# Fast-matmul FFN, first weight group: order of the SP part loads, the ScalarE and VectorE rounds, and weight sums moved into the stage boundary

A Trainium2 kernel in raw Bass, reviewed for correctness before it was run.

## The reference

~~~python
import math
import jax
import jax.numpy as jnp
from jax import lax
import numpy as np
D_MODEL = 1024
BATCH = 1
SEQ = 512
DEPTH = 2
CHUNK = 64
NORM_EPS = 1e-6
L2_EPS = 1e-6
D_FF = 2816
MACARON_WEIGHT = 0.5
DN_HEADS = 4
DN_HEAD_DIM = 128
DN_WIDTH = DN_HEADS * DN_HEAD_DIM
CONV_K = 4
SWA_Q_HEADS = 8
SWA_KV_HEADS = 2
SWA_GROUP = SWA_Q_HEADS // SWA_KV_HEADS
SWA_HEAD_DIM = 64
SWA_Q_WIDTH = SWA_Q_HEADS * SWA_HEAD_DIM
SWA_KV_WIDTH = SWA_KV_HEADS * SWA_HEAD_DIM
SWA_WINDOW = 128
WINDOW_CHUNKS = SWA_WINDOW // CHUNK
ROPE_THETA = 10000.0
MIX_SPLIT_SIZES = (DN_WIDTH, DN_WIDTH, DN_WIDTH, DN_WIDTH, DN_HEADS, DN_HEADS,
                   SWA_Q_WIDTH, SWA_KV_WIDTH, SWA_KV_WIDTH, D_MODEL, D_MODEL)
MIX_IN_WIDTH = sum(MIX_SPLIT_SIZES)
kernel_name = "hybrid_gdn_swa_macaron_block"
def rms_norm(x, gain):
    xf = x.astype(jnp.float32)
    y = xf * lax.rsqrt(jnp.mean(xf * xf, axis=-1, keepdims=True) + NORM_EPS)
    return (y * gain.astype(jnp.float32)).astype(x.dtype)
def l2_norm(x):
    return x * lax.rsqrt(jnp.sum(x * x, axis=-1, keepdims=True) + L2_EPS)
def swiglu(u, w_in, w_out):
    gate, up = jnp.split(u @ w_in, 2, axis=-1)
    return (jax.nn.silu(gate) * up) @ w_out
def causal_depthwise_conv(x, w):
    k = w.shape[0]
    s = x.shape[1]
    xp = jnp.pad(x, ((0, 0), (k - 1, 0), (0, 0)))
    return sum(xp[:, j:j + s] * w[j] for j in range(k))
def apply_rope(t, cos, sin):
    half = t.shape[-1] // 2
    tf = t.astype(jnp.float32)
    t1, t2 = tf[..., :half], tf[..., half:]
    c = cos[None, :, None, :]
    s_ = sin[None, :, None, :]
    return jnp.concatenate([t1 * c - t2 * s_, t2 * c + t1 * s_], axis=-1)
def to_chunks(t, n):
    b = t.shape[0]
    return jnp.moveaxis(t.reshape((b, n, CHUNK) + t.shape[2:]), 3, 2)
def gated_delta_rule(q, k, v, g, beta):
    b, s, h, dk = q.shape
    dv = v.shape[-1]
    n = s // CHUNK
    qc = to_chunks(q * dk ** -0.5, n)
    kc = to_chunks(k, n)
    vc = to_chunks(v, n)
    gc = jnp.cumsum(to_chunks(g, n), axis=-1)
    bc = to_chunks(beta, n)
    idx = jnp.arange(CHUNK)
    causal = idx[:, None] >= idx[None, :]
    strict = idx[:, None] > idx[None, :]
    decay = jnp.exp(jnp.where(causal, gc[..., :, None] - gc[..., None, :], -jnp.inf))
    k_beta = kc * bc[..., None]
    v_beta = vc * bc[..., None]
    lower = jnp.where(strict, jnp.einsum('bnhid,bnhjd->bnhij', k_beta, kc) * decay, 0.0)
    a_mat = jnp.eye(CHUNK, dtype=jnp.float32) + lower
    rhs = jnp.concatenate([v_beta, k_beta * jnp.exp(gc)[..., None]], axis=-1)
    sol = lax.linalg.triangular_solve(a_mat, rhs, left_side=True, lower=True, unit_diagonal=True)
    u_c, w_c = sol[..., :dv], sol[..., dv:]
    attn_qk = jnp.einsum('bnhid,bnhjd->bnhij', qc, kc) * decay
    def step(state, inp):
        q_i, k_i, u_i, w_i, g_i, a_i = inp
        v_new = u_i - jnp.einsum('bhcd,bhde->bhce', w_i, state)
        o = (jnp.einsum('bhcd,bhde->bhce', q_i * jnp.exp(g_i)[..., None], state)
             + jnp.einsum('bhij,bhje->bhie', a_i, v_new))
        g_last = g_i[..., -1]
        state = (state * jnp.exp(g_last)[..., None, None]
                 + jnp.einsum('bhcd,bhce->bhde', k_i * jnp.exp(g_last[..., None] - g_i)[..., None], v_new))
        return state, o
    xs = tuple(jnp.moveaxis(t, 1, 0) for t in (qc, kc, u_c, w_c, gc, attn_qk))
    _, o = lax.scan(step, jnp.zeros((b, h, dk, dv), jnp.float32), xs)
    o = jnp.moveaxis(jnp.moveaxis(o, 0, 1), 2, 3)
    return o.reshape(b, s, h, dv)
def deltanet_branch(q, k, v, z, beta_logit, alpha_logit, conv_w, a_log, dt_bias, out_norm):
    b, s, _ = q.shape
    qkv = jax.nn.silu(causal_depthwise_conv(jnp.concatenate([q, k, v], axis=-1), conv_w))
    qkv = qkv.astype(jnp.float32).reshape(b, s, 3, DN_HEADS, DN_HEAD_DIM)
    qh = l2_norm(qkv[:, :, 0])
    kh = l2_norm(qkv[:, :, 1])
    vh = qkv[:, :, 2]
    beta = jax.nn.sigmoid(beta_logit.astype(jnp.float32))
    g = -jnp.exp(a_log.astype(jnp.float32)) * jax.nn.softplus(
        alpha_logit.astype(jnp.float32) + dt_bias.astype(jnp.float32))
    o = gated_delta_rule(qh, kh, vh, g, beta)
    zh = z.astype(jnp.float32).reshape(b, s, DN_HEADS, DN_HEAD_DIM)
    o = rms_norm(o, out_norm) * jax.nn.silu(zh)
    return o.reshape(b, s, DN_WIDTH)
def swa_sink_branch(q, k, v, sinks, cos, sin):
    b, s, _ = q.shape
    n = s // CHUNK
    qh = apply_rope(q.reshape(b, s, SWA_Q_HEADS, SWA_HEAD_DIM), cos, sin)
    kh = apply_rope(k.reshape(b, s, SWA_KV_HEADS, SWA_HEAD_DIM), cos, sin)
    vh = v.astype(jnp.float32).reshape(b, s, SWA_KV_HEADS, SWA_HEAD_DIM)
    pad = (WINDOW_CHUNKS - 1) * CHUNK
    kp = jnp.pad(kh, ((0, 0), (pad, 0), (0, 0), (0, 0)))
    vp = jnp.pad(vh, ((0, 0), (pad, 0), (0, 0), (0, 0)))
    kb = jnp.concatenate([kp[:, j * CHUNK:j * CHUNK + s].reshape(b, n, CHUNK, SWA_KV_HEADS, SWA_HEAD_DIM)
                          for j in range(WINDOW_CHUNKS)], axis=2)
    vb = jnp.concatenate([vp[:, j * CHUNK:j * CHUNK + s].reshape(b, n, CHUNK, SWA_KV_HEADS, SWA_HEAD_DIM)
                          for j in range(WINDOW_CHUNKS)], axis=2)
    qb = qh.reshape(b, n, CHUNK, SWA_KV_HEADS, SWA_GROUP, SWA_HEAD_DIM)
    scores = jnp.einsum('bnqkgd,bnjkd->bnkgqj', qb, kb) * SWA_HEAD_DIM ** -0.5
    chunk_ids = jnp.arange(n)[:, None] - (WINDOW_CHUNKS - 1) + jnp.arange(WINDOW_CHUNKS)[None, :]
    key_valid = jnp.repeat(chunk_ids >= 0, CHUNK, axis=1)
    scores = jnp.where(key_valid[None, :, None, None, None, :], scores, -jnp.inf)
    sink = sinks.astype(jnp.float32).reshape(SWA_KV_HEADS, SWA_GROUP)[None, None, :, :, None, None]
    m = jnp.maximum(jnp.max(scores, axis=-1, keepdims=True), sink)
    p = jnp.exp(scores - m)
    probs = p / (jnp.sum(p, axis=-1, keepdims=True) + jnp.exp(sink - m))
    out = jnp.einsum('bnkgqj,bnjkd->bnqkgd', probs, vb)
    return out.reshape(b, s, SWA_Q_WIDTH)
def setup_inputs(seed: int = 0) -> dict:
    key = jax.random.key(seed)
    ks = jax.random.split(key, 24)
    f32 = jnp.float32
    def dense(k, fan_in, fan_out):
        return jax.random.normal(k, (DEPTH, fan_in, fan_out), f32) * fan_in ** -0.5
    def gain(k, n):
        return 1.0 + 0.02 * jax.random.normal(k, (DEPTH, n), f32)
    dt = jnp.exp(jax.random.uniform(ks[10], (DEPTH, DN_HEADS), f32, math.log(1e-3), math.log(1e-1)))
    return {
        "x": jax.random.normal(ks[0], (BATCH, SEQ, D_MODEL), f32),
        "ffn1_pre_norm": gain(ks[1], D_MODEL),
        "ffn1_w_in": dense(ks[2], D_MODEL, 2 * D_FF),
        "ffn1_w_out": dense(ks[3], D_FF, D_MODEL),
        "ffn1_post_norm": gain(ks[4], D_MODEL),
        "mix_pre_norm": gain(ks[5], D_MODEL),
        "mix_w_in": dense(ks[6], D_MODEL, MIX_IN_WIDTH),
        "dn_conv_w": jax.random.normal(ks[7], (DEPTH, CONV_K, 3 * DN_WIDTH), f32) * CONV_K ** -0.5,
        "dn_a_log": jnp.log(jax.random.uniform(ks[8], (DEPTH, DN_HEADS), f32, 1.0, 16.0)),
        "dn_dt_bias": dt + jnp.log(-jnp.expm1(-dt)),
        "dn_out_norm": gain(ks[9], DN_HEAD_DIM),
        "swa_sinks": jax.random.normal(ks[11], (DEPTH, SWA_Q_HEADS), f32),
        "w_branch_a": dense(ks[12], DN_WIDTH, D_MODEL),
        "w_branch_b": dense(ks[13], SWA_Q_WIDTH, D_MODEL),
        "mix_w_out": dense(ks[14], D_MODEL, D_MODEL),
        "mix_post_norm": gain(ks[15], D_MODEL),
        "ffn2_pre_norm": gain(ks[16], D_MODEL),
        "ffn2_w_in": dense(ks[17], D_MODEL, 2 * D_FF),
        "ffn2_w_out": dense(ks[18], D_FF, D_MODEL),
        "ffn2_post_norm": gain(ks[19], D_MODEL),
    }
def reference(x, ffn1_pre_norm, ffn1_w_in, ffn1_w_out, ffn1_post_norm, mix_pre_norm, mix_w_in,
              dn_conv_w, dn_a_log, dn_dt_bias, dn_out_norm, swa_sinks, w_branch_a, w_branch_b,
              mix_w_out, mix_post_norm, ffn2_pre_norm, ffn2_w_in, ffn2_w_out, ffn2_post_norm):
    s = x.shape[1]
    half = SWA_HEAD_DIM // 2
    inv_freq = ROPE_THETA ** (-jnp.arange(half, dtype=jnp.float32) / half)
    ang = jnp.arange(s, dtype=jnp.float32)[:, None] * inv_freq[None, :]
    cos, sin = jnp.cos(ang), jnp.sin(ang)
    split_points = [int(p) for p in np.cumsum(MIX_SPLIT_SIZES)[:-1]]
    for l in range(DEPTH):
        x = x + MACARON_WEIGHT * rms_norm(
            swiglu(rms_norm(x, ffn1_pre_norm[l]), ffn1_w_in[l], ffn1_w_out[l]), ffn1_post_norm[l])
        u = rms_norm(x, mix_pre_norm[l])
        (dq, dk, dv, dz, db, da, sq, sk, sv, gate_a, gate_b) = jnp.split(u @ mix_w_in[l], split_points, axis=-1)
        y_a = deltanet_branch(dq, dk, dv, dz, db, da, dn_conv_w[l], dn_a_log[l], dn_dt_bias[l],
                              dn_out_norm[l]).astype(x.dtype)
        y_b = swa_sink_branch(sq, sk, sv, swa_sinks[l], cos, sin).astype(x.dtype)
        merged = (jax.nn.sigmoid(gate_a) * (y_a @ w_branch_a[l])
                  + jax.nn.sigmoid(gate_b) * (y_b @ w_branch_b[l]))
        x = x + rms_norm(merged @ mix_w_out[l], mix_post_norm[l])
        x = x + MACARON_WEIGHT * rms_norm(
            swiglu(rms_norm(x, ffn2_pre_norm[l]), ffn2_w_in[l], ffn2_w_out[l]), ffn2_post_norm[l])
    return x
_drawn_inputs = setup_inputs
def setup_inputs(seed=0):
    import zlib
    import numpy as np
    out = dict(_drawn_inputs(seed))
    spreads = {}
    factors = {'ffn1_post_norm': 2.955,
     'dn_out_norm': 8.839,
     'swa_sinks': 8.0,
     'ffn2_pre_norm': 4.145,
     'ffn2_post_norm': 16.281,
     'mix_post_norm': 3.0}
    for name, (base, spread) in spreads.items():
        noise = np.random.default_rng([zlib.crc32(name.encode()), seed]).standard_normal(out[name].shape)
        drawn = base * np.exp(spread * noise) if base else spread * noise
        out[name] = jnp.asarray(drawn.astype(out[name].dtype))
    for name, factor in factors.items():
        out[name] = (out[name] * factor).astype(out[name].dtype)
    return out
~~~

## The kernel before

This version passed the check below.

Parts that the change does not touch are left out, as marked.

~~~python
import concourse.bass as bass
from concourse import mybir
from contextlib import ExitStack
DEPTH, SEQ, D, FF = 2, 512, 1024, 2816
P = 128
KT = D // P
FT = FF // P
TT = SEQ // P
CH = 64
NCH = SEQ // CH
H = 4
EPS = 1e-6
DK_SCALE = float(P) ** -0.5
SWA_SCALE = float(CH) ** -0.5
RING = 4
RAWS = 2
A_CHUNKS = KT // 2
B_CHUNKS = FT
M_CHUNKS = 56
LAST = 4
LAYER_CHUNKS = 2 * (A_CHUNKS + B_CHUNKS) + M_CHUNKS
CHUNK_A = (0, A_CHUNKS + B_CHUNKS + M_CHUNKS)
CHUNK_M = A_CHUNKS + B_CHUNKS
M_UNITS = 36 * 4 + 4 * 2 + 8 * 4 + 8
LAYER_UNITS = 2 * (4 * A_CHUNKS + B_CHUNKS) + M_UNITS
UNIT_A = (0, 4 * A_CHUNKS + B_CHUNKS + M_UNITS)
UNIT_M = 4 * A_CHUNKS + B_CHUNKS
FFN_TILES, M_TILES = 4, 16
LAYER_TILES = 2 * FFN_TILES + M_TILES
TILE_A = (0, FFN_TILES + M_TILES)
TILE_M = FFN_TILES
HALVES = range(16, 20)
GROUPS = FT // 2
FIRST, FINAL = 1, GROUPS - 1
UNITS = 7
FAST = FINAL * UNITS
LO_SLOTS, HI_SLOTS = 8, 5
# ... lines 38 to 40 left out
MADE = (1, 2, 4, 3)
SEED_B, KEPT_D, SEED_C, KEPT_R = range(4)
# ... lines 43 to 48 left out
G_PRE = (0, 16, 8)
C_CONV = 24
C_ONORM = 72
C_ALOG, C_DT, C_SINK = 73, 77, 81
C_BA = 85
NPAR = C_BA + 64
K_ID, K_ONE, K_TRI, K_STRICT, K_HEAD = (P * i for i in range(5))
# ... lines 56 to 58 left out
K_LEV = K_I8 + 8
LEVELS = (4, 5)
TOP = LEVELS[-1]
K_UP, K_BLK = K_LEV + 64 * len(LEVELS), K_LEV + 64 * len(LEVELS) + 64
NCONST = K_BLK + 64
SB = 16
# ... lines 65 to 119 left out
MIX_STEPS = mix_steps()
# ... lines 121 to 159 left out
USE, USES = count_uses()
# ... lines 161 to 172 left out
def trunk(nc, wstream, swstream, xin, xtin, par, gpost, consts, rope, out):
    f32, f32r = mybir.dt.float32, mybir.dt.float32r
    ALU, ACT, AX = mybir.AluOpType, mybir.ActivationFunctionType, mybir.AxisListType
    ctx = ExitStack()
    with ctx:
# ... lines 178 to 182 left out
        X_AT, HHI_AT, HLO_AT = 0, 16 * kb, 60 * kb
# ... lines 184 to 221 left out
        Z = at("Z", [P, 16, CH], 48 * kb)
        S = at("S", [P, H, P], 48 * kb)
# ... lines 224 to 231 left out
        NN = at("NN", [P, 16, P], 60 * kb)
# ... lines 233 to 247 left out
        LO_AT, HI_AT = (136, 140, 152, 156, 148, 180, 168, 172), (56, 160, 176, 164)
# ... lines 249 to 272 left out
        ps = ctx.enter_context(nc.psum_tensor("ps", [P, 8 * SEQ], f32))
        def bank(b, lo=0, n=SEQ, p0=0, p1=P):
            return ps[p0:p1, b * SEQ + lo:b * SEQ + lo + n]
        x_home = nc.dram_tensor("x_home", [P, TT, D], f32).ap()
        dg_home = nc.dram_tensor("dg_home", [P, SB * (P + 1)], f32).ap()
        sol_home = nc.dram_tensor("sol_home", [16, 8, SB, SB], f32).ap()
        def sem(name, per, grant=0):
            return Signal(ctx.enter_context(nc.semaphore(name)), per, grant)
# ... lines 281 to 393 left out
        def column_tiles(b, a):
            return bank(b, 0, 4 * CH, CH * a, CH * a + CH).rearrange("p (n c) -> p n c", c=CH)
        def of_group(signal, L, f, g):
            return signal.h, signal.at(L, f * FINAL + g)
        def of_move(i, L, f, g):
# ... lines 399 to 401 left out
        def of_part(i, L, f, g):
            return w_in[i][g % 2].h, w_in[i][g % 2].at(L, 8 * FINAL * f + 16 * ((g + 1) // 2))
        def of_unit(signal, L, f, n):
            return signal.h, signal.at(L, f * FAST + n + 1)
        def wide(v):
# ... lines 407 to 409 left out
        def operand(f, g, u):
            n = unit_no(g, u)
            return hir[f][n % HI_SLOTS], lor[f][n % LO_SLOTS][:, :, :]
        def whole(f, g, u):
            return r22[g % 2] if u == Q_C2 else lof[f][unit_no(g, u) % LO_SLOTS][:, :, :]
        def every_other(v, i, a):
# ... lines 416 to 430 left out
        def _(sp):
# ... lines 432 to 439 left out
            for k in range(2, 6):
                load_xt(k)
            sp.dma_start(prm[:, KT:], par[:, KT:]).then_inc(par_in.h, 16)
            sp.dma_start(con[:, 0:P], consts[:, 0:P]).then_inc(id_in.h, 16)
            for k in range(6, KT):
                load_xt(k)
            sp.wait_ge(split_done.h, split_done.at(0, 1))
            sp.dma_start(raw[:, 0, :], wstream[2]).then_inc(raw_ready[2].h, 16)
            for i in range(TT):
                sp.dma_start(x[:, i, :], xin[i]).then_inc(x_in[i].h, 16)
            sp.dma_start(con[:, P:NCONST], consts[:, P:NCONST]).then_inc(con_in.h, 16)
            def load(L, c, s, cols=1024):
                s = (s + 3) % RING
                sp.wait_ge(split_done.h, split_done.at(L, c + 3 - RAWS + 1))
                sp.dma_start(raw[:, s % RAWS, 0:cols], wstream[L * LAYER_CHUNKS + (c + 3)][:, 0:cols]).then_inc(raw_ready[s].h, 16)
            def load_part(L, f, g, i, to):
                sp.dma_start(to, swstream[((2 * L + f) * FINAL + g - 1) * 4 + i].rearrange("p (k c) -> p k c", c=256)) \
                  .then_inc(w_in[i][g % 2].h, 16)
            def ffn(L, f):
                c, unit = CHUNK_A[f], UNIT_A[f]
                load(L, c, c)
                for g in range(FIRST, GROUPS):
                    if g == 1:
                        sp.wait_ge(split_done.h, split_done.at(L, c + 3))
                    elif g == 2:
                        sp.wait_ge(gemm_done.h, gemm_done.at(L, unit + 8))
                    else:
                        sp.wait_ge(*of_unit(unit_done, L, f, unit_no(g, Q_A) - LO_SLOTS))
                    load_part(L, f, g, W_11, whole(f, g, Q_A))
                    if g == 1:
                        if (L, f) == (0, 0):
                            sp.wait_ge(u_lo.h, u_lo.at(0, 0))
                        else:
                            sp.wait_ge(gemm_done.h, gemm_done.at(L, unit - LAST))
                    else:
                        sp.wait_ge(*of_group(sum11, L, f, g - 1))
                        sp.wait_ge(*of_group(sum3, L, f, g - 1))
                    load_part(L, f, g, W_12, r12[:, :, :])
                    if g == 1:
                        sp.wait_ge(gemm_done.h, gemm_done.at(L, unit))
                    elif g == 2:
                        sp.wait_ge(gemm_done.h, gemm_done.at(L, unit + 16))
                        if (L, f) == (0, 0):
                            sp.wait_ge(u_whole.h, u_whole.at(0, 1))
                    else:
                        sp.wait_ge(*of_unit(unit_lo, L, f, unit_no(g - 2, Q_C2)))
                        sp.wait_ge(*of_group(sum22, L, f, g - 2))
                    load_part(L, f, g, W_22, r22[g % 2])
                    if g == 1:
                        sp.wait_ge(gemm_done.h, gemm_done.at(L, unit + 8))
                    else:
                        sp.wait_ge(*of_unit(unit_done, L, f, unit_no(g, Q_A2) - LO_SLOTS))
                    load_part(L, f, g, W_21, whole(f, g, Q_A2))
                for j in range(3):
                    if j < 2:
                        sp.wait_ge(*of_unit(unit_done, L, f, 64 + j))
                    else:
                        sp.wait_ge(split_done.h, split_done.at(L, c + A_CHUNKS + 1))
                    sp.dma_start(raw[:, j % RAWS, :], wstream[L * LAYER_CHUNKS + c + A_CHUNKS + j]).then_inc(raw_ready[(c + j) % RING].h, 16)
                for i in range(B_CHUNKS - 3 * ends(L, 2 * f)):
                    load(L, CHUNK_A[f] + A_CHUNKS + i, CHUNK_A[f] + A_CHUNKS + i)
            for L in range(DEPTH):
                ffn(L, 0)
                for j in range(M_CHUNKS):
                    load(L, CHUNK_M + j, CHUNK_M + j, 512 if j + 3 in HALVES else 1024)
                    if j == 12:
                        for t in range(TT):
                            b = banks_of(("kk", t))[0]
                            sp.wait_ge(misc_out[b].h, misc_out[b].at(L, USE[("kk", t), b] + 1))
                        rows = dg_home.rearrange("(c n) r -> c (n r)", n=8)[:, 0:P * P].rearrange("c (p k) -> p c k", k=P)
                        for a in range(2):
                            h = slice(CH * a, CH * a + CH)
                            sp.dma_start(rows[h, :, h], NN[h, :, 0:CH]).then_inc(dg_out.h, 16)
# ... lines 513 to 529 left out
        def _(pe):
# ... lines 531 to 545 left out
            def first_group(L, st, c):
                for h in range(2):
                    u0, cols = 16 * (st - 1) + 8 * h, slice(2 * P * h, 2 * P * h + 2 * P)
                    for s in range(4):
                        if h == 0:
                            pe.wait_ge(split_done.h, split_done.at(L, c + s + 1))
                        for pair in ((0, 1), (2, 3)) if s == 0 else (range(4),):
                            for i in range(2):
                                k = 2 * s + i
                                pe.wait_ge(u_lo.h, u_lo.at(L, u0 + k + 1))
                                for m in pair:
                                    if h == 0 and k == 0:
                                        pe.wait_ge(u_lo.h, u_lo.at(L, u0 + (3, 4, 7, 8)[m]))
                                    last = mm3(bank(m, 2 * P * h, 2 * P), (c + s) % RING, i * 4 + m, uhi[:, k, cols], ulo[:, k, cols],
                                               k == 0 and h == 0, k == KT - 1)
                                    if h and i:
                                        last.then_inc(gemm_done.h, 1)
                                    if h == 0 and s == 3 and (i, m) in ((0, 3), (1, 1)):
                                        turn_tile(L, st, 3, (i,))
                        if h == 0 and s == 2:
                            turn_tile(L, st, 2)
            def head_group():
                for s in range(4):
                    for i in range(2):
# ... lines 570 to 575 left out
                        for m in range(4):
                            pe.matmul(bank(m), whi[:, s, w[m]], uhi[:, k, :], start=k == 0, stop=False)
                        pe.wait_ge(u_lo.h, u_lo.at(0, 2 * (k + 1) - 16))
                        for m in range(4):
                            pe.matmul(bank(m), whi[:, s, w[m]], ulo[:, k, :], start=False, stop=False)
                        pe.wait_ge(*lo_ready)
                        for m in range(4):
                            last = pe.matmul(bank(m), wlo[:, s, w[m]], uhi[:, k, :], start=False, stop=k == KT - 1)
                            if i:
                                last.then_inc(gemm_done.h, 1)
                        if k == KT - 2:
                            pe.wait_ge(diag_done.h, 1)
# ... lines 588 to 592 left out
            def out_stage(L, n, c, kn, shi, slo, before):
# ... lines 594 to 603 left out
                for k in range(kn - LAST):
                    pe.wait_ge(split_done.h, split_done.at(L, c + k + 1))
                    before(k, None)
                    for t in (2, 3, 0, 1):
                        last = part(k, t)
                    last.then_inc(gemm_done.h, 1)
                end = range(kn - LAST, kn)
                for t in range(2):
                    for k in end:
                        if t == 0:
                            pe.wait_ge(split_done.h, split_done.at(L, c + k + 1))
                            before(k, None)
                        last = part(k, t)
                    last.then_inc(y_done.h, 1)
                part(end[0], 2)
                part(end[0], 3).then_inc(gemm_done.h, 1)
                for k in end[1:]:
                    last = part(k, 2)
# ... lines 622 to 957 left out
        def _(act):
# ... lines 959 to 993 left out
            def u_round(L, st, h):
                for k in range(KT):
                    act.wait_ge(turned.h, turned.at(L, 8 * (st - 1) + 4 * h + 3 + k // 4))
                    if k >= 2:
                        act.wait_ge(u_lo.h, u_lo.at(L, 16 * (st - 1) + 8 * h + k - 1))
                    act.activation(uhi[:, k, 2 * P * h:2 * P * h + 2 * P], turned_at(h, k), ACT.Copy, scale=stage_gain(st, L, k)) \
                       .then_inc(u_hi.h, 1)
            def next_split(L, c, q, unit):
                split((c + q) % RING, (turn(L, 16 * ((c + q) // RING + 1)), gemm_done.at(L, unit + q + 1)))
            def boundary(L, n, c, unit):
                if ends(L, n):
                    for t in range(TT):
# ... lines 1006 to 1025 left out
                u_round(L1, st, 1)
            def unit_round(L, f, g, u):
                n = unit_no(g, u)
                if u in (Q_A, Q_A2, Q_C2):
                    i = {Q_A: W_11, Q_A2: W_21, Q_C2: W_22}[u]
                    act.wait_ge(*of_part(i, L, f, g))
                else:
                    act.wait_ge(*of_group({Q_D: sum3, Q_B: sum22, Q_C: sum11, Q_D2: sum4}[u], L, f, g))
                if n >= HI_SLOTS:
                    act.wait_ge(*of_unit(unit_done, L, f, n - HI_SLOTS))
                elif n == 0 and (L, f) == (0, 0):
                    act.wait_ge(u_lo.h, u_lo.at(0, 0))
                else:
                    act.wait_ge(gemm_done.h, gemm_done.at(L, UNIT_A[f] + (0, 12, 12, 16, 16)[n]))
                    if n == 4 and (L, f) == (0, 0):
                        act.wait_ge(u_whole.h, u_whole.at(0, 1))
                act.activation(operand(f, g, u)[0], whole(f, g, u), ACT.Copy).then_inc(unit_hi.h, 1)
            def combined_round(L, f, i):
                act.wait_ge(c_sum.h, c_sum.at(L, 4 * f + MADE[i]))
                act.activation(chi[i][:, :, :], cf[i][:, :, :], ACT.Copy).then_inc(c_hi.h, 1)
            def second_half_whole(L, f):
                for k in range(KT):
                    act.wait_ge(u_lo.h, u_lo.at(L, 16 * (2 * f - 1) + 8 + k // 4 * 4 + 2 + k % 2 + 1))
                    last = act.activation(uf[:, k, 256:512], turned_at(1, k), ACT.Copy, scale=stage_gain(2 * f, L, k))
                    if k % 4 == 3:
# ... lines 1051 to 1053 left out
            def keep_a(L, f, g):
                act.wait_ge(*of_unit(unit_done, L, f, unit_no(g, Q_A)))
                if g == 2:
                    free_of_first(L, f)
                act.activation(bank(role(g, 1)), bank(role(g, 0)), ACT.Copy, scale=-1.0).then_inc(moved.h, 1)
            def keep_d(L, f, g):
                act.wait_ge(*of_unit(unit_done, L, f, unit_no(g, Q_D)))
                if g > 1:
                    act.wait_ge(*of_group(h2_done, L, f, g - 1))
                act.activation(tmp[:, 1, :], bank(role(g, 3)), ACT.Copy).then_inc(moved.h, 1)
            def keep_b(L, f, g):
                act.wait_ge(*of_unit(unit_done, L, f, unit_no(g, Q_B)))
                if g > 2:
                    act.wait_ge(*of_group(h1_done, L, f, g - 2))
                act.activation(bank(role(g, 2)), bank(role(g, 1)), ACT.Copy).then_inc(moved.h, 1)
                act.activation(tmp[:, 0, :], bank(role(g, 1)), ACT.Copy).then_inc(moved.h, 1)
            def first_tanh(L, f, g):
                if g > 1:
                    act.wait_ge(*of_group(h1_done, L, f, g - 1))
                else:
                    free_of_first(L, f)
# ... lines 1075 to 1077 left out
                else:
                    act.wait_ge(*of_unit(unit_done, L, f, unit_no(g, Q_A2)))
                    act.activation(tmp[:, 4, :], bank(role(g, 0)), ACT.Tanh, scale=0.5).then_inc(tanh_done.h, 1)
            def second_tanh(L, f, g):
                if (L, f) == (0, 0):
                    act.wait_ge(gs2_done.h, g)
                else:
                    act.wait_ge(*of_group(y21_done, L, f, g))
                if g > 1:
                    act.wait_ge(*of_group(h2_done, L, f, g - 1))
                act.activation(tmp[:, 5, :], tmp[:, 0, :], ACT.Tanh, scale=0.5).then_inc(tanh_done.h, 1)
            def first_out(L, f):
                for i in range(2):
# ... lines 1091 to 1093 left out
                    else:
                        act.wait_ge(gemm_done.h, gemm_done.at(L, UNIT_A[f] + 12 + 2 * i + 1))
                        act.activation(tmp[:, 4 + i, :], bank(2 * i), ACT.Tanh, scale=0.5).then_inc(ff_tanh.h, 1)
            def h_round(L, f, k):
                free = {0: Q_D, 1: Q_B, 2: Q_C, 3: Q_C2}.get(k // 4, Q_C2)
                act.wait_ge(*of_unit(unit_done, L, f, unit_no(FINAL, free)))
                if k < 2:
                    act.wait_ge(tile_read.h, tile_read.at(L, TILE_A[f] + 4))
                else:
                    act.wait_ge(*of_group(h2_done, L, f, k // 2))
                act.activation(hhi[:, k, :], hf[:, k, :], ACT.Copy, scale=0.5).then_inc(h_hi.h, 1)
            def ffn(L, f):
                ub, last = UNIT_A[f] + 4 * A_CHUNKS, CHUNK_A[f] + A_CHUNKS
                def out_split(i):
                    c = last + i
                    if i < 4:
                        act.wait_ge(*of_unit(unit_done, L, f, unit_no(FINAL, (Q_A2, Q_C, Q_C, Q_C2)[i])))
                    split(c % RING, (turn(L, 16 * (c // RING + 1)), gemm_done.at(L, ub + max(i - 3, 0))))
                unit_round(L, f, 1, Q_A)
                if (L, f) != (0, 0):
                    second_half_whole(L, f)
                combined_round(L, f, S_3)
                if (L, f) == (0, 0):
                    act.wait_ge(rb_made.h, 1)
                    act.activation(rb[:, :], bank(4), ACT.Copy).then_inc(rb_out.h, 1)
                unit_round(L, f, 1, Q_D)
                combined_round(L, f, S_2)
                unit_round(L, f, 1, Q_B)
                unit_round(L, f, 1, Q_A2)
                keep_a(L, f, 1)
                if (L, f) != (0, 0):
                    first_out(L, f)
                combined_round(L, f, S_1)
                unit_round(L, f, 1, Q_C)
                keep_d(L, f, 1)
                keep_b(L, f, 1)
                unit_round(L, f, 1, Q_D2)
                combined_round(L, f, S_4)
                unit_round(L, f, 1, Q_C2)
                if (L, f) == (0, 0):
                    first_out(L, f)
                unit_round(L, f, 2, Q_A)
                first_tanh(L, f, 1)
                unit_round(L, f, 2, Q_D)
                for g in range(2, GROUPS):
                    second_tanh(L, f, g - 1)
                    unit_round(L, f, g, Q_B)
                    unit_round(L, f, g, Q_A2)
                    keep_a(L, f, g)
                    unit_round(L, f, g, Q_C)
                    keep_d(L, f, g)
                    unit_round(L, f, g, Q_D2)
                    unit_round(L, f, g, Q_C2)
                    keep_b(L, f, g)
                    if g == FINAL:
                        h_round(L, f, 0)
                        h_round(L, f, 1)
                    first_tanh(L, f, g)
                    if g < FINAL:
# ... lines 1153 to 1167 left out
            def mixer(L):
                def ready(step, b):
                    act.wait_ge(misc[b].h, misc[b].at(L, USE[step, b] + 1))
                def do(step):
                    k = step[0]
                    if k == "evac" and step[1] < 38:
# ... lines 1174 to 1176 left out
                        m = i - 16 if 16 <= i < 18 else b
                        act.wait_ge(gemm_done.h, gemm_done.at(L, m_unit(j) + m + 1))
                        if i >= 22:
                            act.activation(gates[:, i - 22, :], bank(b), ACT.Tanh, scale=0.5).then_inc(m_read.h, 1)
# ... lines 1181 to 1375 left out
            def first_split(q):
                if q >= RAWS:
                    act.wait_ge(split_done.h, split_done.at(0, q - RAWS + 1))
                if q == 0:
                    act.wait_ge(half_in.h, 16)
# ... lines 1381 to 1417 left out
        def _(dve):
# ... lines 1419 to 1427 left out
            def split(L, c, s, cols=1024):
                dve.wait_ge(hi_done.h, hi_done.at(L, c + 1))
                dve.tensor_tensor(wlo[:, s, 0:cols], raw[:, s % RAWS, 0:cols], whi[:, s, 0:cols].bitcast(f32), ALU.subtract) \
                   .then_inc(split_done.h, 1)
            def y_mean(L, n, t):
                w = 1.0 if n == 1 else 4.0
# ... lines 1434 to 1457 left out
            def u_rest(L, st, h):
                for k in range(KT):
                    c = slice(2 * P * h, 2 * P * h + 2 * P)
                    dve.wait_ge(u_hi.h, u_hi.at(L, 16 * (st - 1) + 8 * h + k + 1))
                    dve.scalar_tensor_tensor(ulo[:, k, c], turned_at(h, k), stage_gain(st, L, k), uhi[:, k, c].bitcast(f32), ALU.mult,
                                             ALU.subtract).then_inc(u_lo.h, 1)
            def boundary(L, n, c):
                if ends(L, n):
# ... lines 1466 to 1471 left out
                y_mean(L, n, 0)
                y_gain(L, n, 0)
                x_add(L, n, 0)
                y_mean(L, n, 1)
                y_gain(L, n, 1)
                x_mean(L1, st, 0)
                x_add(L, n, 1)
                split(L, c, c % RING)
                x_mean(L1, st, 1)
                y_mean(L, n, 2)
                y_gain(L, n, 2)
                u_rest(L1, st, 0)
                split(L, c + 1, (c + 1) % RING)
                x_add(L, n, 2)
                y_mean(L, n, 3)
                split(L, c + 2, (c + 2) % RING)
                x_mean(L1, st, 2)
                y_gain(L, n, 3)
                x_add(L, n, 3)
                split(L, c + 3, (c + 3) % RING)
                x_mean(L1, st, 3)
                u_rest(L1, st, 1)
            def sum_3(L, f, g):
                dve.wait_ge(*of_part(W_12, L, f, g))
                dve.wait_ge(*of_part(W_22, L, f, g))
                if g > 1:
                    dve.wait_ge(*of_unit(unit_done, L, f, unit_no(g, Q_D) - LO_SLOTS))
                dve.tensor_tensor(whole(f, g, Q_D), r12[:, :, :], r22[g % 2], ALU.add).then_inc(sum3.h, 1)
            def sum_11(L, f, g):
                dve.wait_ge(*of_part(W_11, L, f, g))
                dve.wait_ge(*of_part(W_12, L, f, g))
                if g > 1:
                    dve.wait_ge(*of_unit(unit_done, L, f, unit_no(g, Q_C) - LO_SLOTS))
                dve.tensor_tensor(whole(f, g, Q_C), r12[:, :, :], whole(f, g, Q_A), ALU.add).then_inc(sum11.h, 1)
            def sum_22(L, f, g):
                dve.wait_ge(*of_group(sum11, L, f, g))
                dve.wait_ge(*of_part(W_22, L, f, g))
                if g > 1:
                    dve.wait_ge(*of_unit(unit_done, L, f, unit_no(g, Q_B) - LO_SLOTS))
                else:
                    dve.wait_ge(gemm_done.h, gemm_done.at(L, UNIT_A[f] + 4))
                dve.tensor_tensor(whole(f, g, Q_B), whole(f, g, Q_C), r22[g % 2], ALU.add).then_inc(sum22.h, 1)
            def sum_4(L, f, g):
                dve.wait_ge(*of_group(sum22, L, f, g))
                dve.wait_ge(*of_part(W_21, L, f, g))
                if g > 1:
                    dve.wait_ge(*of_unit(unit_done, L, f, unit_no(g, Q_D2) - LO_SLOTS))
                else:
                    dve.wait_ge(gemm_done.h, gemm_done.at(L, UNIT_A[f] + 16))
                dve.tensor_tensor(whole(f, g, Q_D2), whole(f, g, Q_B), whole(f, g, Q_A2), ALU.add).then_inc(sum4.h, 1)
            def unit_rest(L, f, g, u):
                hi, lo = operand(f, g, u)
                dve.wait_ge(*of_unit(unit_hi, L, f, unit_no(g, u)))
                if u == Q_C2:
                    if g == 1:
                        dve.wait_ge(gemm_done.h, gemm_done.at(L, UNIT_A[f] + 4))
                    else:
                        dve.wait_ge(*of_unit(unit_done, L, f, unit_no(g, u) - LO_SLOTS))
                dve.tensor_tensor(lo, whole(f, g, u), hi.bitcast(f32), ALU.subtract).then_inc(unit_lo.h, 1)
            def part_of_u(i):
                row, col = (0, 4, 0, 4)[i], (0, 0, 256, 256)[i]
                return uf[:, row:row + 4, col:col + 256]
            def whole_part(L, f, i):
                part = slice(4 * (i % 2), 4 * (i % 2) + 4), slice(256 * (i // 2), 256 * (i // 2) + 256)
                dve.wait_ge(u_lo.h, u_lo.at(L, 16 * (2 * f - 1) + 16))
                dve.tensor_tensor(uf[:, part[0], part[1]], uhi[:, part[0], part[1]].bitcast(f32), ulo[:, part[0], part[1]].bitcast(f32),
                                  ALU.add).then_inc((u_whole if i // 2 else u_sum).h, 1)
            def combine(L, f, i):
                if i == S_3:
                    dve.wait_ge(u_whole.h, u_whole.at(L, 2 * f + 1))
                    dve.wait_ge(u_sum.h, u_sum.at(L, 2 * f + 1))
                    ins = dve.tensor_tensor(cf[S_3][:, :, :], part_of_u(0), part_of_u(2), ALU.subtract)
                elif i == S_2:
                    dve.wait_ge(c_sum.h, c_sum.at(L, 4 * f + MADE[S_3]))
                    dve.wait_ge(u_whole.h, u_whole.at(L, 2 * f + 2))
                    ins = dve.tensor_tensor(cf[S_2][:, :, :], cf[S_3][:, :, :], part_of_u(3), ALU.add)
                elif i == S_1:
                    dve.wait_ge(u_whole.h, u_whole.at(L, 2 * f + 2))
                    ins = dve.tensor_tensor(cf[S_1][:, :, :], part_of_u(2), part_of_u(3), ALU.subtract)
                else:
                    dve.wait_ge(c_sum.h, c_sum.at(L, 4 * f + MADE[S_2]))
                    dve.wait_ge(u_sum.h, u_sum.at(L, 2 * f + 2))
                    ins = dve.tensor_tensor(cf[S_4][:, :, :], part_of_u(1), cf[S_2][:, :, :], ALU.subtract)
                ins.then_inc(c_sum.h, 1)
            def combined_rest(L, f, i):
                dve.wait_ge(c_hi.h, c_hi.at(L, 4 * f + i + 1))
                dve.tensor_tensor(clo[i][:, :, :], cf[i][:, :, :], chi[i][:, :, :].bitcast(f32), ALU.subtract).then_inc(c_lo.h, 1)
            def y22(L, f, g):
                dve.wait_ge(*of_unit(unit_done, L, f, unit_no(g, Q_C)))
                dve.wait_ge(*of_move(KEPT_D, L, f, g))
                dve.tensor_tensor(tmp[:, 1, :], bank(role(g, 2)), tmp[:, 1, :], ALU.subtract).then_inc(y22_done.h, 1)
            def y21(L, f, g):
                dve.wait_ge(*of_unit(unit_done, L, f, unit_no(g, Q_D2)))
                dve.wait_ge(*of_move(KEPT_R, L, f, g))
                dve.tensor_tensor(tmp[:, 0, :], bank(role(g, 3)), tmp[:, 0, :], ALU.subtract).then_inc(y21_done.h, 1)
                if (L, f) == (0, 0):
                    dve.wait_ge(*of_group(y21_done, L, f, g))
                    dve.tensor_tensor(wide(tmp[:, 0, :]), wide(tmp[:, 0, :]), rb_half(1), ALU.mult).then_inc(gs2_done.h, 1)
            def rb_half(i):
                return rb[:, 256 * i:256 * i + 256].rearrange("p (a c) -> p a c", a=1).to_broadcast([P, 2, 256])
            def scaled_a(L, f, g):
                dve.wait_ge(*of_unit(unit_done, L, f, unit_no(g, Q_A2)))
                dve.tensor_tensor(wide(tmp[:, 2, :]), wide(bank(role(g, 0))), rb_half(0), ALU.mult).then_inc(gs1_done.h, 1)
            def first_gate(L, f, g):
                dve.wait_ge(*of_tanh(1, L, f, g))
                source = tmp[:, 2, :] if (L, f) == (0, 0) else bank(role(g, 0))
                dve.scalar_tensor_tensor(tmp[:, 4, :], tmp[:, 4, :], 1.0, source, ALU.add, ALU.mult).then_inc(gate1.h, 1)
            def h_half(g, i):
                return hf[:, 2 * g:2 * g + 2, 256 * i:256 * i + 256]
            def first_h(L, f, g):
                dve.wait_ge(*of_unit(unit_done, L, f, unit_no(g, Q_C2)))
                dve.wait_ge(*of_group(gate1, L, f, g))
                if (L, f) == (0, 0):
                    dve.tensor_tensor(wide(tmp[:, 4, :]), wide(tmp[:, 4, :]), wide(bank(role(g, 2))), ALU.mult).then_inc(hs_done.h, 1)
# ... lines 1586 to 1589 left out
            def second_h(L, f, g):
                dve.wait_ge(*of_tanh(2, L, f, g))
                dve.scalar_tensor_tensor(tmp[:, 5, :], tmp[:, 5, :], 1.0, tmp[:, 0, :], ALU.add, ALU.mult).then_inc(gate2.h, 1)
                dve.wait_ge(*of_group(gate2, L, f, g))
                if (L, f) == (0, 0):
                    dve.tensor_tensor(tmp[:, 5, :], tmp[:, 5, :], tmp[:, 1, :], ALU.mult).then_inc(hs_done.h, 1)
# ... lines 1596 to 1599 left out
            def first_out(L, f):
                if (L, f) == (0, 0):
                    dve.wait_ge(rb_out.h, 1)
                    for i in range(2):
                        dve.wait_ge(gemm_done.h, gemm_done.at(0, 12 + 2 * i + 1))
                        dve.tensor_tensor(tmp[:, 2 + i, :], bank(2 * i), rb[:, :], ALU.mult).then_inc(tile_read.h, 1)
                    for i in range(2):
                        dve.wait_ge(ff_tanh.h, ff_tanh.at(0, i + 1))
                        dve.scalar_tensor_tensor(tmp[:, 4 + i, :], tmp[:, 4 + i, :], 1.0, tmp[:, 2 + i, :], ALU.add, ALU.mult).then_inc(silu_scaled.h, 1)
                        dve.wait_ge(silu_scaled.h, i + 1)
                        dve.wait_ge(gemm_done.h, gemm_done.at(0, 12 + 2 * i + 2))
                        dve.tensor_tensor(tmp[:, 4 + i, :], tmp[:, 4 + i, :], bank(2 * i + 1), ALU.mult).then_inc(h_scaled.h, 1)
                    for i in range(2):
                        dve.wait_ge(h_scaled.h, i + 1)
                        dve.tensor_tensor(hf[:, i, :], tmp[:, 4 + i, :], rb[:, :], ALU.mult).then_inc(tile_read.h, 1)
                    return
                for i in range(2):
                    dve.wait_ge(ff_tanh.h, ff_tanh.at(L, 2 * f + i + 1))
                    dve.scalar_tensor_tensor(tmp[:, 4 + i, :], tmp[:, 4 + i, :], 1.0, bank(2 * i), ALU.add, ALU.mult).then_inc(tile_read.h, 1)
                    dve.wait_ge(gemm_done.h, gemm_done.at(L, UNIT_A[f] + 12 + 2 * i + 2))
                    dve.wait_ge(tile_read.h, tile_read.at(L, TILE_A[f] + 2 * i + 1))
                    dve.tensor_tensor(hf[:, i, :], tmp[:, 4 + i, :], bank(2 * i + 1), ALU.mult).then_inc(tile_read.h, 1)
            def h_rest(L, f, k):
                dve.wait_ge(h_hi.h, h_hi.at(L, f * FT + k + 1))
                dve.scalar_tensor_tensor(hlo[:, k, :], hf[:, k, :], 0.5, hhi[:, k, :].bitcast(f32), ALU.mult, ALU.subtract) \
                   .then_inc(h_lo.h, 1)
            def ffn(L, f):
                last = CHUNK_A[f] + A_CHUNKS
                sum_11(L, f, 1)
                unit_rest(L, f, 1, Q_A)
                sum_3(L, f, 1)
                if (L, f) != (0, 0):
                    whole_part(L, f, 0)
                combine(L, f, S_3)
                sum_22(L, f, 1)
                combine(L, f, S_2)
                combined_rest(L, f, S_3)
                unit_rest(L, f, 1, Q_D)
                if (L, f) != (0, 0):
                    whole_part(L, f, 1)
                combine(L, f, S_4)
                sum_4(L, f, 1)
                unit_rest(L, f, 1, Q_B)
                combined_rest(L, f, S_2)
                unit_rest(L, f, 1, Q_A2)
                combine(L, f, S_1)
                combined_rest(L, f, S_1)
                unit_rest(L, f, 1, Q_C)
                unit_rest(L, f, 1, Q_D2)
                combined_rest(L, f, S_4)
                unit_rest(L, f, 1, Q_C2)
                y22(L, f, 1)
                first_out(L, f)
                sum_11(L, f, 2)
                unit_rest(L, f, 2, Q_A)
                sum_3(L, f, 2)
                if (L, f) == (0, 0):
                    scaled_a(L, f, 1)
                first_gate(L, f, 1)
                y21(L, f, 1)
                sum_22(L, f, 2)
                unit_rest(L, f, 2, Q_D)
                sum_4(L, f, 2)
                for g in range(2, GROUPS):
                    first_h(L, f, g - 1)
                    unit_rest(L, f, g, Q_B)
                    unit_rest(L, f, g, Q_A2)
                    second_h(L, f, g - 1)
                    unit_rest(L, f, g, Q_C)
# ... lines 1669 to 1704 left out
            def mixer(L):
# ... lines 1706 to 1711 left out
                def do(step):
# ... lines 1713 to 1737 left out
                    elif k == "evac" and step[1] >= 38:
                        i = step[1]
                        b = (i - 38) % 4
                        dve.wait_ge(gemm_done.h, gemm_done.at(L, m_unit(2 * ((i - 38) // 4) + 41) + b + 1))
                        if i < 46:
                            i -= 38
# ... lines 1744 to 1829 left out
                    elif k == "solve":
                        dve.wait_ge(tri_in.h, tri_in.at(L, 16))
                        dve.wait_ge(sol_init.h, sol_init.at(L, 1))
                        X = sol[:, 0:SB * SB].rearrange("p (i j) -> p i j", j=SB)
# ... lines 1834 to 2113 left out
DVE_LINKS = 100
ACT_LINKS = 2
POOL_LINKS = 1
def constants():
# ... lines 2118 to 2139 left out
    rope = np.stack([np.tile(np.cos(ang), (4, 1)), np.concatenate([-np.sin(ang)] * 2 + [np.sin(ang)] * 2)], 1)
# ... lines 2141 to 2201 left out
def kernel(**inputs):
# ... lines 2203 to 2213 left out
    for name, v in (("wstream", ws), ("swstream", sw), ("x", x), ("xt", xt), ("par", par), ("gp", gp), ("con", con), ("rope", rope)):
        arrays[f"in_{name}_dram"] = v
        args.append(nc.dram_tensor(f"in_{name}_dram", v.shape, _mybir.dt.from_np(v.dtype), kind="ExternalInput").ap())
    args.append(nc.dram_tensor("out_0_dram", (TT, P, D), _mybir.dt.float32, kind="ExternalOutput").ap())
# ... lines 2218 to 2222 left out
~~~

## The change

The change shortens the start of each FFN's seven-product section. SP now fetches parts W_12 and W_22 of group 1 ahead of W_11, so that they arrive while the previous stage finishes. VectorE forms the group's first two weight sums inside the stage boundary, before `u_rest(L1, st, 1)`. ScalarE rounds the C and D2 weights earlier and rounds S_4 before S_1, in the order VectorE makes them, and `combined_rest` takes its `c_hi` count from `MADE` to match.

~~~diff
--- before.py
+++ after.py
@@ -457,39 +457,37 @@
                   .then_inc(w_in[i][g % 2].h, 16)
             def ffn(L, f):
                 c, unit = CHUNK_A[f], UNIT_A[f]
                 load(L, c, c)
-                for g in range(FIRST, GROUPS):
-                    if g == 1:
-                        sp.wait_ge(split_done.h, split_done.at(L, c + 3))
-                    elif g == 2:
+                if (L, f) == (0, 0):
+                    sp.wait_ge(u_lo.h, u_lo.at(0, 0))
+                else:
+                    sp.wait_ge(gemm_done.h, gemm_done.at(L, unit - LAST))
+                load_part(L, f, 1, W_12, r12[:, :, :])
+                sp.wait_ge(gemm_done.h, gemm_done.at(L, unit))
+                load_part(L, f, 1, W_22, r22[1])
+                sp.wait_ge(split_done.h, split_done.at(L, c + 3))
+                load_part(L, f, 1, W_11, whole(f, 1, Q_A))
+                sp.wait_ge(gemm_done.h, gemm_done.at(L, unit + 8))
+                load_part(L, f, 1, W_21, whole(f, 1, Q_A2))
+                for g in range(2, GROUPS):
+                    if g == 2:
                         sp.wait_ge(gemm_done.h, gemm_done.at(L, unit + 8))
                     else:
                         sp.wait_ge(*of_unit(unit_done, L, f, unit_no(g, Q_A) - LO_SLOTS))
                     load_part(L, f, g, W_11, whole(f, g, Q_A))
-                    if g == 1:
-                        if (L, f) == (0, 0):
-                            sp.wait_ge(u_lo.h, u_lo.at(0, 0))
-                        else:
-                            sp.wait_ge(gemm_done.h, gemm_done.at(L, unit - LAST))
-                    else:
-                        sp.wait_ge(*of_group(sum11, L, f, g - 1))
-                        sp.wait_ge(*of_group(sum3, L, f, g - 1))
+                    sp.wait_ge(*of_group(sum11, L, f, g - 1))
+                    sp.wait_ge(*of_group(sum3, L, f, g - 1))
                     load_part(L, f, g, W_12, r12[:, :, :])
-                    if g == 1:
-                        sp.wait_ge(gemm_done.h, gemm_done.at(L, unit))
-                    elif g == 2:
+                    if g == 2:
                         sp.wait_ge(gemm_done.h, gemm_done.at(L, unit + 16))
                         if (L, f) == (0, 0):
                             sp.wait_ge(u_whole.h, u_whole.at(0, 1))
                     else:
                         sp.wait_ge(*of_unit(unit_lo, L, f, unit_no(g - 2, Q_C2)))
                         sp.wait_ge(*of_group(sum22, L, f, g - 2))
                     load_part(L, f, g, W_22, r22[g % 2])
-                    if g == 1:
-                        sp.wait_ge(gemm_done.h, gemm_done.at(L, unit + 8))
-                    else:
-                        sp.wait_ge(*of_unit(unit_done, L, f, unit_no(g, Q_A2) - LO_SLOTS))
+                    sp.wait_ge(*of_unit(unit_done, L, f, unit_no(g, Q_A2) - LO_SLOTS))
                     load_part(L, f, g, W_21, whole(f, g, Q_A2))
                 for j in range(3):
                     if j < 2:
                         sp.wait_ge(*of_unit(unit_done, L, f, 64 + j))
@@ -1119,17 +1117,17 @@
                 unit_round(L, f, 1, Q_D)
                 combined_round(L, f, S_2)
                 unit_round(L, f, 1, Q_B)
                 unit_round(L, f, 1, Q_A2)
+                unit_round(L, f, 1, Q_C)
                 keep_a(L, f, 1)
                 if (L, f) != (0, 0):
                     first_out(L, f)
+                unit_round(L, f, 1, Q_D2)
+                combined_round(L, f, S_4)
                 combined_round(L, f, S_1)
-                unit_round(L, f, 1, Q_C)
                 keep_d(L, f, 1)
                 keep_b(L, f, 1)
-                unit_round(L, f, 1, Q_D2)
-                combined_round(L, f, S_4)
                 unit_round(L, f, 1, Q_C2)
                 if (L, f) == (0, 0):
                     first_out(L, f)
                 unit_round(L, f, 2, Q_A)
@@ -1489,8 +1487,11 @@
                 y_gain(L, n, 3)
                 x_add(L, n, 3)
                 split(L, c + 3, (c + 3) % RING)
                 x_mean(L1, st, 3)
+                if st != 1:
+                    sum_11(L1, st // 2, 1)
+                    sum_3(L1, st // 2, 1)
                 u_rest(L1, st, 1)
             def sum_3(L, f, g):
                 dve.wait_ge(*of_part(W_12, L, f, g))
                 dve.wait_ge(*of_part(W_22, L, f, g))
@@ -1553,9 +1554,9 @@
                     dve.wait_ge(u_sum.h, u_sum.at(L, 2 * f + 2))
                     ins = dve.tensor_tensor(cf[S_4][:, :, :], part_of_u(1), cf[S_2][:, :, :], ALU.subtract)
                 ins.then_inc(c_sum.h, 1)
             def combined_rest(L, f, i):
-                dve.wait_ge(c_hi.h, c_hi.at(L, 4 * f + i + 1))
+                dve.wait_ge(c_hi.h, c_hi.at(L, 4 * f + MADE[i]))
                 dve.tensor_tensor(clo[i][:, :, :], cf[i][:, :, :], chi[i][:, :, :].bitcast(f32), ALU.subtract).then_inc(c_lo.h, 1)
             def y22(L, f, g):
                 dve.wait_ge(*of_unit(unit_done, L, f, unit_no(g, Q_C)))
                 dve.wait_ge(*of_move(KEPT_D, L, f, g))
@@ -1624,11 +1625,12 @@
                 dve.scalar_tensor_tensor(hlo[:, k, :], hf[:, k, :], 0.5, hhi[:, k, :].bitcast(f32), ALU.mult, ALU.subtract) \
                    .then_inc(h_lo.h, 1)
             def ffn(L, f):
                 last = CHUNK_A[f] + A_CHUNKS
-                sum_11(L, f, 1)
+                if (L, f) == (0, 0):
+                    sum_11(L, f, 1)
+                    sum_3(L, f, 1)
                 unit_rest(L, f, 1, Q_A)
-                sum_3(L, f, 1)
                 if (L, f) != (0, 0):
                     whole_part(L, f, 0)
                 combine(L, f, S_3)
                 sum_22(L, f, 1)
@@ -1642,10 +1644,10 @@
                 unit_rest(L, f, 1, Q_B)
                 combined_rest(L, f, S_2)
                 unit_rest(L, f, 1, Q_A2)
                 combine(L, f, S_1)
+                unit_rest(L, f, 1, Q_C)
                 combined_rest(L, f, S_1)
-                unit_rest(L, f, 1, Q_C)
                 unit_rest(L, f, 1, Q_D2)
                 combined_rest(L, f, S_4)
                 unit_rest(L, f, 1, Q_C2)
                 y22(L, f, 1)
~~~

## The check

The check is the build for the chip, then a run in the instruction-level simulator with its race detector on. The run must end, and the outputs must be finite and agree with the reference within bounds. The ways it can end:

A. it passes
B. a data race: two accesses to the same memory (SBUF, PSUM or DRAM) that nothing orders, a PSUM bank conflict among them
C. a semaphore race: a wait that different increments can meet, or an increment or clear that is not ordered with a wait and can change what the wait sees
D. deadlock or hang: instructions wait on each other for ever, whether the build finds the cycle, the simulator stops, or the run times out
E. NaN or inf turns up in an output or on the way
F. wrong values: finite, but they differ from the reference by more than the check allows
G. a read of memory that was never written or still holds another tile's data, or an access out of bounds
H. the build refuses the kernel: no space, an operand or instruction that the hardware rules do not allow, or a check of the builder such as low-precision accumulation
I. the chip stops the program with an error

## The review, before the run

**c_hi and c_lo counts.** VectorE makes the sums in the order S_3, S_2, S_4, S_1, and `MADE = (1, 2, 4, 3)` says the same. ScalarE now rounds in that order, so `c_hi` is 3 after S_4 and 4 after S_1. `c_hi.at(L, 4 * f + MADE[i])` fits. `combined_rest` still runs S_3, S_2, S_1, S_4, so any consumer counting `c_lo` by `i + 1` is unaffected. A PE wait on `c_hi` by `i + 1` would break. The PE unit code is not shown, but a three-pass product needs the lo half and so would normally wait on `c_lo`.

**Unit counts.** Both engines still emit A, D, B, A2, C, D2, C2, so `unit_hi` and `unit_lo` stay n + 1. The `moved` order is still keep_a, keep_d, then the two of keep_b.

**Deadlock, boundary.** `sum_11` and `sum_3` need W_11, W_12 and W_22. SP needs `split_done` c+2, then `gemm_done` unit-4, unit, then `split_done` c+3. The four splits and the last `x_mean` precede the sums on VectorE, and that `x_mean` needs the previous output stage finished. W_21 waits for unit+8, which needs `u_rest(1)`, but neither moved sum needs W_21. No cycle.

**Deadlock, group 1.**
- C's rounding (n = 4) waits for `sum11` and unit+16, neither of which needs `keep_a`.
- D2 (n = 5) waits for unit A done and `sum4`.
- `combined_rest(S_1)` now sits behind D2, S_4 and S_1 on ScalarE. These need only unit A, the `first_out` waits and sums VectorE has already issued.
- `keep_b` needs unit B, which needs `keep_a`, S_2 and B's lo; all come earlier. No cycle.

**Each sum once.** `st // 2` maps 2 to f=1 and 0 to f=0; the mixer stage is skipped. `ffn(0, 0)` does its own sums.

**Buffers.** The waits suggest raw[0] and raw[1] at 136 and 140 kb, whi at 152 to 168 and wlo at 168 to 184.
- `sum_3` writes lo slot 1 (140), apparently raw[1]. ScalarE's read is ordered by `hi_done` before `split(c + 3)`, which is VectorE's last read and stands earlier in program order. The old `sum_11` / in-place `unit_rest` A pair already relied on that kind of same-engine write after read. The Trainium skill's TensorE page gives VectorE a strict FIFO queue.
- C's hi slot is the fifth, outside the four shown in `HI_AT`. Its waits (unit+16, and `u_whole` in the first FFN) match the quarter of uhi/ulo that only the sums use. Losing `keep_a` in front removes no needed order.
- D2 reuses hi slot 0 only after unit A is done.
- W_11's target still waits for `split_done` c+3.
- `w_in` is kept per part and parity, so a new order among parts does not mix counts.

**Least trust.** There are two places.
1. W_12 and W_22 used to stand behind `split_done` c+3, which implied the whole previous output stage. W_12 now rests on `gemm_done.at(L, unit - LAST)` plus `split_done` c+2. After an FFN, that leaves hhi tiles up to k = 17 free, that is, up to 52 kb, which suits r12 at 48 kb. After the mixer it holds only if the last merged tiles are not there. W_22 has `gemm_done` unit, which closes PE.
2. `sum_11` writes the 148 kb slot with no wait for group 1. It no longer follows the turn of tile 3 and `u_round(1)`. If a scaled-x scratch read by PE lived there, this would race. No shown line places one there.

**Numerics and shapes.** Same operations on the same operands; no new tile or dtype.

Chances: A 67%, B 16%, C 2%, D 6%, E 1%, F 3%, G 2%, H 2%, I 1%.

Forecast: A

## The result

The version failed with a data race.

~~~text
RaceCondition: Single-core race (core 0)
WRITE(lof01_127) without proper synchronization with prior op READ(raw_54) which is DVE instruction #17, but this WRITE is only synchronized with DVE instructions through #12.
Prior Instruction I-20101 : DVE TensorTensor wait:S[hi_done]>=4 out=[dt.float32r@wlo_56_set+3072:[[4096, 128], [1, 1024]]] in=[dt.float32@raw_54_set+1024:[[2048, 128], [1, 1024]], dt.float32@whi_55_set+3072:[[4096, 128], [1, 1024]]] op=AluOpType.subtract  update:S[split_done]++1
Current Instruction I-20117 : DVE TensorTensor wait:S[w_in2_1]>=16 out=[dt.float32@lof01_127_set:[[1024, 128], [1, 1024]]] in=[dt.float32@r12_167_set:[[1024, 128], [1, 1024]], dt.float32@r22_168_set:[[1024, 128], [1, 1024]]] op=AluOpType.add  update:S[sum3]++1
~~~

## The repair

A later version passed the same check. Against the failing version:

~~~diff
--- before.py
+++ after.py
@@ -1491,18 +1491,20 @@
                 if st != 1:
                     sum_11(L1, st // 2, 1)
                     sum_3(L1, st // 2, 1)
                 u_rest(L1, st, 1)
             def sum_3(L, f, g):
                 dve.wait_ge(*of_part(W_12, L, f, g))
                 dve.wait_ge(*of_part(W_22, L, f, g))
                 if g > 1:
                     dve.wait_ge(*of_unit(unit_done, L, f, unit_no(g, Q_D) - LO_SLOTS))
+                else:
+                    dve.wait_ge(split_done.h, split_done.at(L, CHUNK_A[f] + 4))
                 dve.tensor_tensor(whole(f, g, Q_D), r12[:, :, :], r22[g % 2], ALU.add).then_inc(sum3.h, 1)
             def sum_11(L, f, g):
                 dve.wait_ge(*of_part(W_11, L, f, g))
                 dve.wait_ge(*of_part(W_12, L, f, g))
                 if g > 1:
                     dve.wait_ge(*of_unit(unit_done, L, f, unit_no(g, Q_C) - LO_SLOTS))
                 dve.tensor_tensor(whole(f, g, Q_C), r12[:, :, :], whole(f, g, Q_A), ALU.add).then_inc(sum11.h, 1)
             def sum_22(L, f, g):
                 dve.wait_ge(*of_group(sum11, L, f, g))
~~~

## Why

**Where it happened.** The prior instruction waits for `S[hi_done]>=4`, reads `raw_54_set+1024` and `whi_55_set+3072`, and updates `split_done`. That is `split` for chunk 3 of layer 0: slot 3 of whi, and `raw[:, s % RAWS, ...]` with 3 % 2 = 1. The current instruction waits for `S[w_in2_1]>=16`. On the semaphore of the odd groups, `of_part` gives 16 only for L = 0, f = 0, g = 1, because f = 1 already gives 8·10 + 16 = 96. So this is `sum_3(0, 0, 1)` in the branch kept inside `ffn`, not the call moved into `boundary`. Its target `lof01` is lo slot 1, listed at 140 kb, and by the tool's report it shares bytes with the second raw slot.

**What ordered it.** Both instructions run on VectorE, and the detector wants a semaphore chain from the split's completion to the write. For g = 1, `sum_3` waits only for W_12 and W_22. `sum_11`, just ahead of it, waits for W_11 and W_12. The largest split count SP waits for before these four loads is

`sp.wait_ge(split_done.h, split_done.at(L, c + 3))`

With c = 0 that is three splits, which frees raw[0]. Nothing in these waits asks for the fourth split, the last reader of raw[1]. The tool says the same: the read is "DVE instruction #17" and the write is synchronized "through #12".

**Why the earlier version passed.** There `unit_rest(L, f, 1, Q_A)` stood between `sum_11` and `sum_3`, and waited for `unit_hi` from ScalarE. The new SP order cannot be what removed the ordering. `sum_11` still brings VectorE the W_11 wait, and the waits written just before W_12 and W_22 are the same ones as before. By elimination, the ordering past #17 most likely came through that `unit_hi` wait, from ScalarE's earlier work. Moving `sum_3` above `unit_rest` removed it.

**Repair.** The lines that matter are

`else:`
`dve.wait_ge(split_done.h, split_done.at(L, CHUNK_A[f] + 4))`

For the failing trip the count of splits is 4. Each split adds 1 on completion, and the tool shows the fourth carrying `update:S[split_done]++1`. The wait therefore holds `sum_3` until the reader of raw[1] has finished. That is a real ordering of the two accesses. It cannot deadlock, because the fourth split stands earlier on the same engine. The branch covers the first group of all four FFNs. The surrounding lines of `sum_3`, `sum_11` and `boundary` are context and unchanged. The repaired version passed with the new SP order, the ScalarE order and the `MADE` count in place, so none of these was at fault.

**Not settled.** Which ScalarE wait carried the old ordering is not shown, nor which VectorE instruction is #12. Whether the moved call in `boundary` would also have been reported without the repair is not run, since the detector stopped at the first FFN.

## On a chip

Harm on a chip is not shown and looks unlikely: the hazard is a later write over an earlier read on one engine, and the Trainium skill's VectorE page says that a pipeline flush follows each Vector operation, though it adds that a next operation that is not held starts earlier. That page measures stale data for same-engine read-after-write and gives no measurement for write-after-read, so safety without the semaphore is not established either.

## The review in hindsight

The review found the exact pair and then dismissed it. It wrote that "`sum_3` writes lo slot 1 (140), apparently raw[1]" and that `split(c + 3)` "is VectorE's last read and stands earlier in program order". It took program order on one engine as enough for the race detector.

The supporting step was also weak: "The old `sum_11` / in-place `unit_rest` A pair already relied on that kind of same-engine write after read." `unit_rest` reads the bytes it overwrites, and it waits for `unit_hi`. `sum_3` does neither. Why the detector accepted the old pair is not shown, so it could not vouch for a different one. As for the last split read of raw[0], slot 0 did have a semaphore: `split_done.at(L, c + 3)` ahead of W_11.

The code held the answer. For slot 0 the author waits for three splits. The same count for slot 1 is four, and no wait on the path to `sum_3` reaches four. The code also makes VectorE wait on its own signals elsewhere, as in `sum_22` on `sum11`.

The review's "`ffn(0, 0)` does its own sums" is right as a count, but the review does not note that there too `sum_3` had moved ahead of `unit_rest`. The places it trusted least were the early W_12 and W_22 loads and the 148 kb slot, which no run above reported.

## What to carry to other kernels

When an instruction is moved ahead of another on the same engine, list the waits of the one it passes: they may be the only ordering the moved instruction had. For each buffer it writes, count the semaphore value that frees that very slot; a wait that frees slot 0 need not free slot 1. Under a race detector like this one, program order on one engine need not close a write-after-read between aliased tensors. Find the semaphore.
